# Forward pass of a twelve-stage network mixing feed-forward, recurrent and attention blocks

A Trainium2 kernel in Tile, and a series of changes to it. Each change is traced through the code, then its result is given.

The kernel runs the stages of `STAGES` over 256 rows, kept as two 128-row tiles `self.X[0]` and `self.X[1]`, and a dry run first records the order of all weight units. `prep` loads each unit by DMA and splits it into a high and a low part, and `mm3` adds three matmuls per product into PSUM banks of the tags `pj`, `pa` and `pb`, with 3, 3 and 2 slots. In `sparse`, twelve score banks pass through a software pipeline: `scores` and `exps` at step i, `turn` two steps later, `values` three steps later, `close` four steps after a group's last bank. `to_T` transposes a finished group into the quads `yq`, from which `out_part` multiplies by the output weights into `po`. Data dependencies are tracked by Tile, while `InOrder` keeps the matmul and vector streams of `sparse` in code order and `after` adds single order edges.

## The inputs

The reference program's inputs, by name, type and shape:

~~~text
x: float32 [1, 256, 1024]
positions: int32 [1, 256]
ffn_norm: float32 [2, 2, 1024]
ffn_w_gate: float32 [2, 2, 1024, 2816]
ffn_w_up: float32 [2, 2, 1024, 2816]
ffn_w_down: float32 [2, 2, 2816, 1024]
mix_norm: float32 [2, 1024]
hy_w_in: float32 [1, 1024, 5656]
hy_conv_w: float32 [1, 4, 1536]
hy_conv_b: float32 [1, 1536]
hy_dt_bias: float32 [1, 16]
hy_a_log: float32 [1, 16]
hy_d_skip: float32 [1, 16]
hy_ssd_norm: float32 [1, 1024]
hy_igate_bias: float32 [1, 4]
hy_fgate_bias: float32 [1, 4]
hy_mlstm_norm: float32 [1, 1024]
hy_w_out: float32 [1, 2048, 1024]
sa_w_in: float32 [1, 1024, 1736]
sa_q_norm: float32 [1, 64]
sa_k_norm: float32 [1, 64]
sa_w_out: float32 [1, 1024, 1024]
ffn1_norm_2: float32 [2, 1024]
ffn1_w1_2: float32 [2, 1024, 2816]
ffn1_w3_2: float32 [2, 1024, 2816]
ffn1_w2_2: float32 [2, 2816, 1024]
mix_norm_2: float32 [2, 1024]
w_in_2: float32 [2, 1024, 6752]
na_q_norm_2: float32 [2, 64]
na_k_norm_2: float32 [2, 64]
na_rpb_2: float32 [2, 8, 15, 31]
gla_gf_up_2: float32 [2, 16, 256]
gla_gf_bias_2: float32 [2, 256]
gla_gb_up_2: float32 [2, 16, 256]
gla_gb_bias_2: float32 [2, 256]
gla_out_norm_2: float32 [2, 128]
mla_cq_norm_2: float32 [2, 256]
mla_ckv_norm_2: float32 [2, 256]
mla_w_uq_2: float32 [2, 256, 768]
mla_w_ukv_2: float32 [2, 256, 1024]
mla_q_norm_2: float32 [2, 192]
mla_k_norm_2: float32 [2, 192]
w_br_na_2: float32 [2, 512, 1024]
w_br_gla_2: float32 [2, 512, 1024]
w_br_mla_2: float32 [2, 512, 1024]
w_out_2: float32 [2, 1024, 1024]
ffn2_norm_2: float32 [2, 1024]
ffn2_w1_2: float32 [2, 1024, 2816]
ffn2_w3_2: float32 [2, 1024, 2816]
ffn2_w2_2: float32 [2, 2816, 1024]
~~~

## The kernel

This version passes the check below. Parts that the changes do not touch are left out, as marked.

~~~python
from contextlib import ExitStack, nullcontext
import concourse.bass as bass
from concourse import mybir
F32 = mybir.dt.float32
F32R = mybir.dt.float32r
BF16 = mybir.dt.bfloat16
I32 = mybir.dt.int32
U32 = mybir.dt.uint32
AF = mybir.ActivationFunctionType
OP = mybir.AluOpType
AX = mybir.AxisListType
D = 1024
DFF = 2816
NB = DFF // 256
EPS = 1e-6
BIG = 2.0 ** 100
TAKEN = -3.4e38
C_ID, C_TRIU, C_ONES, C_CAUS, C_MF, C_MB, C_COS, C_SIN, C_INV = (
    0, 128, 256, 384, 512, 640, 768, 896, 1024)
NCONST = 1056
INV_FREQ_HEX = (
    "0000803f11f93f3f9af50f3f9be8d73e9be8a13e24d4723e8718363e778d083e"
# ... lines 23 to 26 left out
    def __getattr__(self, name):
        return self
    def __call__(self, *a, **k):
        return self
    def __getitem__(self, key):
        return self
class InOrder:
    def __init__(self, kern, eng):
        self.kern, self.eng, self.last = kern, eng, None
    def __getattr__(self, name):
        fn = getattr(self.eng, name)
        def call(*a, **k):
            with self.kern.after(self.last):
                self.last = fn(*a, **k)
            return self.last
        return call
STAGES = ["f0", "hy", "f1", "f2", "sa", "f3", "g0", "m0", "g1", "g2", "m1", "g3"]
class Kern:
    URGENT = 400
    NR, NHL, LOOK, NQ = 4, 5, 3, 5
    def __init__(self, nc, tc, A, out, stages, order, es):
# ... lines 48 to 57 left out
        P = self.pool
# ... lines 59 to 67 left out
    def pool(self, name, bufs, psum=None, es=None):
        kw = {"space": bass.MemoryType.PSUM} if psum else {}
        return (es or self.es).enter_context(
            self.tc.tile_pool(name=name, bufs=bufs, reuse_waits="tile", **kw))
    def t(self, pool, shape, tag, dt=F32, **kw):
        self.n += 1
        return pool.tile(list(shape), dt, name=f"{tag}_{self.n}", tag=tag, **kw)
    def small(self, shape, tag, dt=F32, **kw):
        return self.t(self.sm, shape, tag, dt, **kw)
    def pj(self):
        return self.t(self.psp, [128, 512], "pj", bufs=3)
    def pa(self):
        return self.t(self.psp, [128, 512], "pa", bufs=3)
    def pb(self):
        return self.t(self.psp, [128, 512], "pb", bufs=2)
    def four(self):
        return [[self.pj(), self.pj()], [self.pj(), self.pa()]]
    copy_pins, prep_pins, prep_pin = (), (), None
    loaded = None
    def pinned(self, pins, rest=None):
        return self.after(pins.pop(0) if pins else rest)
    def prep(self):
        nc = self.nc
        parts, kstep, w, slot, pool = self.order[len(self.made)]
        n = kstep * w
        r = self.t(self.rr, [128, 1024], "raw")
        rv = r[:, :n].rearrange("p (k n) -> p k n", n=w)
        off = 0
        for name, idx, k0, nk, c0, ncol in parts:
            src = self.A[name]
            for i in idx:
                src = src[i]
            src = src[k0 * 128:(k0 + nk) * 128, c0:c0 + ncol].rearrange("(k p) n -> p k n", p=128)
            with self.after(self.loaded):
                self.loaded = nc.sync.dma_start(rv[:, :, off:off + ncol], src)
            off += ncol
        if slot:
            h, l = (self.t(getattr(self, pool), [128, 1024], tag, F32R) for tag in slot)
        else:
            h, l = self.t(self.hh, [128, 1024], "wh", F32R), self.t(self.ll, [128, 1024], "wl", F32R)
        with self.pinned(() if slot else self.copy_pins):
            nc.scalar.activation(h[:, :n], r[:, :n], AF.Copy)
        name, _, k0, _, c0, _ = parts[0]
        eng = nc.gpsimd if self.on_pool(name, k0, c0) else nc.vector
        with self.pinned(() if slot else self.prep_pins, self.prep_pin):
            eng.tensor_tensor(l[:, :n], r[:, :n], h[:, :n].bitcast(F32), op=OP.subtract)
        self.made.append((h[:, :n].rearrange("p (k n) -> p k n", n=w), l[:, :n].rearrange("p (k n) -> p k n", n=w)))
        self.ring.append(not slot)
    def on_pool(self, name, k0, c0):
        return name == "sa_w_in" and c0 in (0, 512) or name == "sa_w_out" and k0 < 2
    def unit(self, *parts, slot=None, pool="phase"):
        u = (tuple(parts), parts[0][3], sum(p[5] for p in parts), slot, pool)
        if self.dry:
            if u not in self.index:
                self.index[u] = len(self.order)
                self.order.append(u)
            return Dry(), Dry()
        self.used = max(self.used, self.index[u] + 1)
        self.ahead(self.index[u] + 1)
        return self.made[self.index[u]]
    def ahead(self, upto):
        while len(self.made) < min(len(self.order), upto + self.LOOK):
            n = len(self.made)
            if self.hold is not None and self.order[n][3] is None and sum(self.ring[self.hold:n]) >= self.NHL:
                assert n >= upto
                return
            self.prep()
    def held(self):
        self.hold = self.used
    def mm3(self, out, a, b, start, stop, mm=None):
        mm = mm or self.nc.tensor.matmul
        mm(out, a[0], b[0], start=start, stop=False)
        mm(out, a[0], b[1], start=False, stop=False)
        return mm(out, a[1], b[0], start=False, stop=stop)
    def quad(self):
        return (self.t(self.hq, [128, 2, 4, 128], "qh", F32R), self.t(self.hq, [128, 2, 4, 128], "ql", F32R))
    def to_T(self, src, t, quad, n=4, bank=None, nc=None):
        nc = nc or self.nc
        p = (bank or self.pa)()
        for k in range(n):
            pe = nc.tensor.transpose(p[:, k * 128:(k + 1) * 128], src[:, k * 128:(k + 1) * 128], self.ident)
        pv = p[:, :n * 128].rearrange("p (k n) -> p k n", k=n)
        hv, lv = quad[0][:, t, 0:n, :], quad[1][:, t, 0:n, :]
        act = nc.scalar.activation(hv, pv, AF.Copy)
        dve = nc.vector.tensor_tensor(lv, pv, hv.bitcast(F32), op=OP.subtract)
        return pe, act, dve
    def kt(self, quads, k, t=None):
        q = quads[k // 4]
        t = slice(0, 2) if t is None else t
        return q[0][:, t, k % 4, :], q[1][:, t, k % 4, :]
    def rstd(self, ss, n, inv_n, tag, eps=EPS):
        nc = self.nc
        m = self.small([128, n], tag + "m")
        nc.vector.tensor_scalar(m, ss, inv_n, eps, op0=OP.mult, op1=OP.add)
        r = self.small([128, n], tag + "r")
        nc.gpsimd.tensor_tensor(r, m, self.mhalf[:, :n], op=OP.pow)
        return r
    def row(self, pool, src, n, tag, **kw):
        r = self.t(pool, [128, n], tag, **kw)
        self.nc.sync.dma_start(r, src.unsqueeze(0).to_broadcast([128, n]))
        return r
    def load_gain(self, j, first=None, src0=None):
# ... lines 170 to 172 left out
        A = self.A
# ... lines 174 to 191 left out
    def urgent(self):
        return self.tc.high_priority(offset=self.URGENT)
    def norm(self, t, late):
        nc = self.nc
        X = self.X[t]
        at = {"pe": [], "act": [], "dve": [], "xg": []}
        def factor():
            ss, m = self.small([128, 2], "ss"), self.small([128, 2], "nm")
# ... lines 200 to 207 left out
            r = self.small([128, 1], "nr")
            nc.gpsimd.tensor_tensor(r, m[:, 1:2], self.mhalf[:, :1], op=OP.pow)
            return r
        def rest(r):
            for j in range(2):
                s = slice(j * 512, j * 512 + 512)
                xg = self.t(self.nrm, [128, 512], "xg", bufs=2)
                if r is None:
                    g = nc.vector.tensor_tensor(xg, X[:, s], self.gain[:, s], op=OP.mult)
                else:
                    g = nc.vector.scalar_tensor_tensor(xg, X[:, s], r, self.gain[:, s], op0=OP.mult, op1=OP.mult)
                for e, i in zip(("pe", "act", "dve"), self.to_T(xg, t, self.hT[j])):
                    at[e].append(i)
                at["xg"].append(g)
        self.rs.pop(t, None)
        with self.urgent():
            if late:
                rest(None)
                self.rs[t] = factor()
            else:
                rest(factor())
        return at
    def after(self, pin):
        return self.tc.issue_after(pin.ins) if pin is not None and not self.dry else nullcontext()
    feed = ()
    def fed(self):
        pin, self.feed = (self.feed[0], self.feed[1:]) if self.feed else (None, ())
        return self.after(pin)
    def proj_nat(self, hT, nk, name, idx, cols, evac, first=False):
        w = sum(c[1] for c in cols)
        step = max(s for s in (1, 2, 4, 8) if s * w <= 1024 and nk % s == 0)
        p = [self.pj(), self.pj()]
        unit = lambda k0: self.unit(*[(name, idx, k0, step, c0, n) for c0, n in cols])
        def products(k0, u, t):
            for k in range(step):
                at = self.mm3(p[t][:, :w], self.kt(hT, k0 + k, t), (u[0][:, k, :], u[1][:, k, :]),
                              k0 + k == 0, k0 + k == nk - 1)
            return at
        if first:
            self.held()
            us = [(k0, unit(k0)) for k0 in range(0, nk, step)]
            at = None
            for t in range(2):
                with self.after(at):
                    for k0, u in us:
                        last = products(k0, u, t)
                at = last
                evac(t, p[t])
            self.hold = None
            return
        for k0 in range(0, nk, step):
            u = unit(k0)
            with self.fed():
                for t in range(2):
                    products(k0, u, t)
        for t in range(2):
            evac(t, p[t])
    def proj_chan(self, hT, nk, name, idx, cols, evac):
        w = sum(c[1] for c in cols)
        nf = (w + 127) // 128
        step = max(s for s in (1, 2, 4, 8) if s * w <= 1024 and nk % s == 0)
        p = [self.pj() for _ in range(nf)]
        for k0 in range(0, nk, step):
            u = self.unit(*[(name, idx, k0, step, c0, n) for c0, n in cols])
            with self.fed():
                for f in range(nf):
                    n = min(128, w - f * 128)
                    for k in range(step):
                        self.mm3(p[f][:n, :256].rearrange("p (t n) -> p t n", t=2), (u[0][:, k, f * 128:f * 128 + n], u[1][:, k, f * 128:f * 128 + n]),
                                 self.kt(hT, k0 + k), k0 + k == 0, k0 + k == nk - 1)
        for f in range(nf):
            evac(f, p[f])
    def out_proj(self, quads, name, idx, nk, finish, slots, scale=1.0):
        nc = self.nc
        p = self.four()
# ... lines 283 to 296 left out
        self.close(p, lambda t, j, n: products((t,), (j,), (range(late, half), range(half, nk))[n]), scale, finish)
    def close(self, p, products, scale, finish, copied=None):
        look, self.LOOK = self.LOOK, 0
        pins = [None] * 3
        for t in range(2):
            for j in range(2):
                with self.after(pins[j]):
                    products(t, j, 0)
                with self.after(pins[j + 1]):
                    last = products(t, j, 1)
                s = slice(j * 512, j * 512 + 512)
                with self.urgent():
                    x = self.nc.vector.scalar_tensor_tensor(self.X[t][:, s], p[t][j], scale, self.X[t][:, s], op0=OP.mult, op1=OP.add)
                if self.last:
                    self.nc.sync.dma_start(self.out[0][t * 128:t * 128 + 128, s], self.X[t][:, s])
                if self.last:
                    pins = [last] * 3
            at = finish(t)
            if t == 0:
                self.LOOK = look
                pins = [last] * 3
                if at and t in self.rs:
                    pins = [last, at["pe"][0], at["pe"][1]]
                    self.copy_pins = [copied, copied, at["act"][0]]
                    self.prep_pins = [at["xg"][1], at["xg"][1], at["dve"][1]]
                elif at:
                    self.copy_pins = [copied, at["sq"], at["sq"]]
                    self.prep_pins = [x, at["xg"][1], at["dve"][1]]
                self.ahead(self.used)
            elif at and t in self.rs:
                self.copy_pins = []
                self.prep_pins = [at["xg"][1], at["dve"][1]]
            elif at:
                self.copy_pins = [at["sq"]] * 2
                self.prep_pins = [at["xg"][1]] * 2
    def ffn(self, wg, wu, wd, idx, finish):
        nc = self.nc
        hT, rs = self.hT, dict(self.rs)
        with ExitStack() as es:
# ... lines 336 to 340 left out
            def gu(b):
                q = [self.pb(), self.pb()]
                G[b] = (self.t(pool, [128, 2, 2, 128], "gh", F32R, bufs=4), self.t(pool, [128, 2, 2, 128], "gl", F32R, bufs=4))
                unit = lambda k0: self.unit((wg, idx, k0, 2, b * 256, 256), (wu, idx, k0, 2, b * 256, 256))
                def products(k0, u, t):
                    for k in range(2):
                        at = self.mm3(q[t], self.kt(hT, k0 + k, t), (u[0][:, k, :], u[1][:, k, :]), k0 + k == 0, k0 + k == 7)
                    return at
                def gated(t):
                    sg = self.t(pool, [128, 256], "sg")
                    nc.scalar.activation(sg, q[t][:, :256], AF.Silu, scale=rs[t])
                    g = self.t(pool, [128, 256], "g")
                    nc.vector.scalar_tensor_tensor(g, q[t][:, 256:], rs[t], sg, op0=OP.mult, op1=OP.mult)
                    return self.to_T(g, t, G[b], n=2)
                if b in (0, NB - 1):
                    self.held()
                    us = [(k0, unit(k0)) for k0 in range(0, 8, 2)]
                    at = None
                    for t in range(2):
                        with self.after(at):
                            for k0, u in us:
                                last = products(k0, u, t)
                        at = last
                        chain = gated(t)
                    self.hold = None
                    if b:
                        self.gate_act = chain[1]
                else:
                    for k0 in range(0, 8, 2):
                        u = unit(k0)
                        for t in range(2):
                            products(k0, u, t)
                    for t in range(2):
                        gated(t)
            def down(b, ts, js=(0, 1)):
                for k in range(2):
                    if (b, k) not in us:
                        us[b, k] = self.unit((wd, idx, b * 2 + k, 1, 0, 1024), slot=late.get((b, k)))
                    u = us[b, k]
                    for t in ts:
                        lh = (G[b][0][:, t, k, :], G[b][1][:, t, k, :])
                        for j in js:
                            s = slice(j * 512, j * 512 + 512)
                            at = self.mm3(pd[t][j], lh, (u[0][:, 0, s], u[1][:, 0, s]),
                                          b == 0 and k == 0, b == NB - 1 and k == 1)
                return at
            for b in range(NB):
# ... lines 388 to 390 left out
                if 1 <= b < NB - 1:
                    down(b - 1, (0, 1))
            self.close(pd, lambda t, j, n: down(NB - 2 + n, (t,), (j,)), 0.5, finish, self.gate_act)
    def hybrid(self, finish):
        nc, A, hT = self.nc, self.A, self.hT
        es = ExitStack()
        pool = self.pool("hy", 1, es=es)
        T = lambda shape, tag, dt=F32, **kw: self.t(pool, shape, tag, dt, **kw)
        W = "hy_w_in"
# ... lines 400 to 433 left out
        def v_proj(j):
            def evv(t, p):
                dst, src = v1[t][:, 2 * j:2 * j + 2, 0:256], p.rearrange("p (h n) -> p h n", h=2)
                if t == 0:
                    nc.scalar.activation(dst, src, AF.Copy)
                else:
                    nc.vector.tensor_copy(dst, src)
            self.proj_nat(hT, 8, W, (0,), [(3600 + j * 512, 512)], evv, first=j == 0)
        def conv_proj(i):
            self.proj_chan(hT, 8, W, (0,), [(1024 + i * 256, 256)], conv(i))
        pre = T([128, 2, 24], "pre")
        def gates(f, p):
            g = T([24, 256], "gT")
            nc.scalar.activation(g, p[:24, :256], AF.Copy)
            q = self.pa()
            for t in range(2):
                nc.tensor.transpose(q[:, t * 24:t * 24 + 24], g[:, t * 128:t * 128 + 128], ident[:24, :24])
            nc.vector.tensor_tensor(pre, q[:, :48].rearrange("p (t n) -> p t n", t=2),
                                    b24.unsqueeze(1).to_broadcast([128, 2, 24]), op=OP.add)
# ... lines 453 to 483 left out
        def states():
            q = self.pa()
            for g in range(2):
                nc.tensor.transpose(q[:, g * 128:g * 128 + 128], bct[:, g, 0:128], ident)
            nc.scalar.activation(bn, q[:, :256].rearrange("p (g n) -> p g n", g=2), AF.Copy)
        def ssd(c):
# ... lines 490 to 506 left out
            for g in range(2):
                gs = slice(g * 512, g * 512 + 512)
                yp = self.pa()
                for hg in range(2):
                    row = self.pa()
                    L = T([128, 4, 128], "L", bufs=2)
# ... lines 513 to 536 left out
        def q_proj(i):
            def evq(f, p):
                nc.scalar.activation(qT[:, i * 2 + f, :], p[:, :256], AF.Copy, scale=128.0 ** -0.5)
            self.proj_chan(hT, 8, W, (0,), [(2576 + i * 256, 256)], evq)
        def k_proj(i):
            def evk(f, p):
                nc.vector.tensor_copy(kT[:, i * 2 + f, :], p[:, :256])
            self.proj_chan(hT, 8, W, (0,), [(3088 + i * 256, 256)], evk)
# ... lines 545 to 656 left out
    def attention(self, T, banks, scores, vals, dv, y, bank, obank, ahead, late):
# ... lines 658 to 661 left out
        def first(k):
# ... lines 663 to 665 left out
            S, E = scores(t, hs)
# ... lines 667 to 671 left out
        def second(k):
            t, hs = banks[k]
            E = Es.pop(k).rearrange("p h n -> p (h n)")
# ... lines 675 to 677 left out
            PT = T([128, 4, 128], "sPT", bufs=2)
# ... lines 679 to 686 left out
            for j, h in enumerate(hs):
                for b in range(2):
                    at["V", k] = nc.tensor.matmul(acc[t][:, h * dv:h * dv + dv], PT[:, j * 2 + b, :], vals(b, h), start=b == 0, stop=b == 1)
        def close(t):
            rs = den[t][:, :n]
            nc.vector.reciprocal(rs, rs)
            on = T([128, 512], "sE", bufs=2)
            nc.vector.tensor_tensor(hv(on), hv(acc[t]), rs.unsqueeze(2).to_broadcast([128, n, dv]), op=OP.mult)
            self.to_T(on, t, y)
# ... lines 696 to 706 left out
    def rope_tables(self):
# ... lines 708 to 710 left out
        T = lambda shape, tag, dt=F32: self.t(pool, shape, tag, dt)
        C = lambda shape, tag, dt=F32: self.t(self.sa_out, shape, tag, dt)
# ... lines 713 to 726 left out
        MAGIC = 1.5 * 2.0 ** 23
# ... lines 728 to 750 left out
        def gained(name, scale, tag):
            g = self.row(pool, A[name][0], 64, "gn")
            a, b = C([128, 2, 64], tag + "a"), C([128, 2, 64], tag + "b")
            nc.vector.scalar_tensor_tensor(a, cs2, scale, g.unsqueeze(1).to_broadcast([128, 2, 64]), op0=OP.mult, op1=OP.mult)
            for o in (0, 32):
                nc.vector.scalar_tensor_tensor(b[:, :, o:o + 32], sn2[:, :, o:o + 32], scale,
                                               g[:, 32 - o:64 - o].unsqueeze(1).to_broadcast([128, 2, 32]),
                                               op0=OP.mult, op1=OP.mult)
            return a, b
        qa, qb = gained("sa_q_norm", 0.125, "qn")
        ka, kb = gained("sa_k_norm", 1.0, "kn")
        self.tables = maskid, cs2, sn2, qa, qb, ka, kb, cz, cm
        es.close()
    def sa_in(self, j):
        slot = (f"lh{j}", f"ll{j}") if j < 3 else None
        if j < 2:
            return self.unit(("sa_w_in", (0,), j * 4, 4, 1664, 72), ("sa_w_in", (0,), j * 4, 4, 1024, 128), slot=slot, pool="sa_out")
        return self.unit(("sa_w_in", (0,), j * 2 - 4, 2, 1152, 512), slot=slot, pool="sa_out")
    def sa_w_out(self, k):
        slot = (f"lh{k - 5}", f"ll{k - 5}") if k > 4 else None
        return self.unit(("sa_w_out", (0,), k, 1, 0, 1024), slot=slot, pool="sa_out")
    def sparse(self, finish):
        A, hT = self.A, self.hT
        es = ExitStack()
        pool = self.pool("sa", 1, es=es)
        T = lambda shape, tag, dt=F32, **kw: self.t(pool, shape, tag, dt, **kw)
        ident = self.ident
        maskid, cs2, sn2, qa, qb, ka, kb, cz, cm = self.tables
        hv = lambda ap: ap.rearrange("p (h n) -> p h n", n=64)
        at = {}
        class nc:
            tensor, vector = InOrder(self, self.nc.tensor), InOrder(self, self.nc.vector)
            scalar, gpsimd = self.nc.scalar, self.nc.gpsimd
        mm, V = nc.tensor.matmul, nc.vector
        kz = T([128, 2, 2, 256], "kz")
        nc.gpsimd.memset(kz[64:128, :, 0, :], 0.0)
        nc.gpsimd.memset(kz[0:64, :, 1, :], 0.0)
        qiT = T([128, 2, 4, 128], "qiT")
        v = T([128, 2, 64], "v")
        wi = T([128, 2, 8], "wi")
        qT = T([128, 2, 8, 128], "qT")
        def rope(out, x, a, b, H, copies=1, r=None):
            tmp = T([128, 512], "rt", bufs=2)[:, :H * 64]
            half = lambda ap: ap.rearrange("p h (o n) -> p h o n", o=2)
            wide = lambda ap: ap.unsqueeze(1).to_broadcast([128, H, 64])
            if r is None:
                V.tensor_tensor(half(hv(tmp)), half(hv(x))[:, :, ::-1, :], half(wide(b)), op=OP.mult)
                V.tensor_tensor(hv(x), hv(x), wide(a), op=OP.mult)
            else:
                V.scalar_tensor_tensor(half(hv(tmp)), half(hv(x))[:, :, ::-1, :], r, half(wide(b)), op0=OP.mult, op1=OP.mult)
                V.scalar_tensor_tensor(hv(x), hv(x), r, wide(a), op0=OP.mult, op1=OP.mult)
            two = lambda ap: ap.unsqueeze(1).to_broadcast([128, copies, H * 64])
            return V.tensor_tensor(out, two(x), two(tmp), op=OP.add)
        def transp(src, n, bank=None):
            q = (bank or self.pb)()
            for k in range(n):
                nc.tensor.transpose(q[:, k * 128:k * 128 + 128], src[:, k * 128:k * 128 + 128], ident)
            return q
        def products(p, us, step, w, t, ks):
            for k in ks:
                h, l = us[k // step]
                self.mm3(p[:, :w], self.kt(hT, k, t), (h[:, k % step, :], l[:, k % step, :]), k == 0, k == 7, mm)
# ... lines 813 to 826 left out
        def key(t, i, p, r):
            o = T([128, 128], f"ko{i}", bufs=2)
            ov = o.rearrange("p (d n) -> p d n", d=2)
            if i == 0:
                rope(ov, p[:, 0:64], cs2[:, t, :], sn2[:, t, :], 1, 2)
            else:
                rope(ov, p[:, 72:136], ka[:, t, :], kb[:, t, :], 1, 2, r)
            return o
        def key_T(t, i, o):
            q = transp(o, 1, self.pa)
            for d in range(2):
                b = slice(d * 64, d * 64 + 64)
                nc.scalar.activation(kz[b, i, d, t * 128:t * 128 + 128], q[b, 0:128], AF.Copy)
        def wide(t, p, a, b):
            o = T([128, 512], "qo", bufs=3)
            rope(o.unsqueeze(1), p, a[:, t, :], b[:, t, :], 8)
            return o
        def wide_T(dst, o, bank=None):
            q = transp(o, 4, bank)
            nc.scalar.activation(dst, q.rearrange("p (k n) -> p k n", k=4), AF.Copy)
        mb = [T([128, 128 * (t + 1)], f"mb{t}", BF16) for t in range(2)]
        sc = [T([128, 128 * (t + 1)], f"sc{t}") for t in range(2)]
        def index_scores(t):
            nk = 128 * (t + 1)
            hn = 4 // (t + 1)
            qs = []
            for h0 in range(0, 8, hn):
                q = (self.pa if h0 < 6 else self.pb)()
                for j in range(0, hn, 2):
                    mm(q[:, j * nk:j * nk + 2 * nk].rearrange("p (d n) -> p d n", d=2),
                       qiT[:, t, (h0 + j) // 2, :], kz[:, 0, :, 0:nk], start=True, stop=True)
                nc.scalar.activation(q, q, AF.Relu)
                qs.append(q)
            return qs
        def weigh(t, qs):
            nk = 128 * (t + 1)
            hn = 4 // (t + 1)
            for h in range(8):
                V.scalar_tensor_tensor(sc[t], qs[h // hn][:, h % hn * nk:h % hn * nk + nk], wi[:, t, h:h + 1],
                                       cz[:, 256 - nk:] if h == 0 else sc[t], op0=OP.mult, op1=OP.add)
        def top(t, rounds):
            for n in rounds:
                m8 = self.small([128, 8], "m8")
                V.max(m8, sc[t])
                V.match_replace(sc[t], m8, sc[t], TAKEN)
            if n == 7:
                at["mb", t] = V.scalar_tensor_tensor(mb[t], sc[t], -3.2e38, cm[:, 256 - 128 * (t + 1):], op0=OP.is_gt, op1=OP.subtract)
        qr = {}
        def q_square(t, p):
            sq = T([128, 512], "on", bufs=2)
            nc.scalar.activation(sq, p, AF.Square)
            return sq
        def q_norm(t, j, sq):
            ss = self.small([128, 8], "qss")
            V.tensor_reduce(ss, hv(sq), axis=AX.X, op=OP.add)
            m = self.small([128, 8], "qm")
            V.tensor_scalar(m, ss, 1.0 / 64, EPS, op0=OP.mult, op1=OP.add)
            qr[t, j] = T([128, 8], f"qr{t}{j}")
            nc.gpsimd.tensor_tensor(qr[t, j], m, self.mhalf[:, :8], op=OP.pow)
        def q_units(j):
            self.held()
            us = [self.unit(("sa_w_in", (0,), k, 2, j * 512, 512)) for k in range(0, 8, 2)]
            self.hold = None
            return us
        yq = [self.quad(), self.quad()]
        acc, den = {}, {}
        banks = [(t, g, h0) for t, g in ((0, 0), (0, 1), (1, 0), (1, 1)) for h0 in range(0, 8, 4 // (t + 1))]
        Ss, Es, PTs = {}, {}, {}
        def scores(i):
            t, g, h0 = banks[i]
            nk = 128 * (t + 1)
            hn = 4 // (t + 1)
            S = Ss[i] = self.pa()
            Sv = S.rearrange("p (j n) -> p j n", j=hn)
            mm(Sv, maskid, mb[t].unsqueeze(1).to_broadcast([128, hn, nk]), start=True, stop=False)
            for j in range(0, hn, 2):
                mm(Sv[:, j:j + 2, :], qT[:, t, g * 4 + (h0 + j) // 2, :], kz[:, 1, :, 0:nk], start=False, stop=j + 2 == hn)
        def exps(i):
            t, g, h0 = banks[i]
            nk = 128 * (t + 1)
            hn = 4 // (t + 1)
            Sv = Ss[i].rearrange("p (j n) -> p j n", j=hn)
            if h0 == 0:
                den[t, g] = T([128, 8], "rs", bufs=2)
            r = qr[t, g]
            nm = self.small([128, hn], "snm", bufs=4)
            V.tensor_reduce(nm, Sv, axis=AX.X, op=OP.max, negate=True)
            at["nm", i] = V.tensor_tensor(nm, nm, r[:, h0:h0 + hn], op=OP.mult)
            E = Es[i] = T([128, 512], "sE", bufs=3)
            for j in range(hn):
                nc.scalar.activation(E[:, j * nk:j * nk + nk], Sv[:, j, :], AF.Exp, bias=nm[:, j:j + 1], scale=r[:, h0 + j:h0 + j + 1],
                                     accum_out=den[t, g][:, h0 + j:h0 + j + 1])
        def turn(i):
            q, E = Ss.pop(i), Es.pop(i)
            for b in range(4):
                nc.tensor.transpose(q[:, b * 128:b * 128 + 128], E[:, b * 128:b * 128 + 128], ident)
            PT = PTs[i] = T([128, 4, 128], "sPT", bufs=2)
            if i % 2:
                V.tensor_copy(PT, q.rearrange("p (b n) -> p b n", b=4))
            else:
                nc.scalar.activation(PT, q.rearrange("p (b n) -> p b n", b=4), AF.Copy)
        def values(i):
            t, g, h0 = banks[i]
            PT = PTs.pop(i)
            if h0 == 0:
                acc[t, g] = self.pb()
            for n in range(4):
                h, b = h0 + n // (t + 1), n % (t + 1)
                mm(acc[t, g][:, h * 64:h * 64 + 64], PT[:, n, :], v[:, b, :], start=b == 0, stop=b == t)
        def close(t, g):
            on = T([128, 512], "on", bufs=2)
            rs = den[t, g]
            V.reciprocal(rs, rs)
            V.tensor_tensor(hv(on), hv(acc[t, g]), rs.unsqueeze(2).to_broadcast([128, 8, 64]), op=OP.mult)
            return on
        po = {}
        def out_part(t, ks, js=(0, 1)):
            for k in ks:
                u = self.sa_w_out(k)
                for j in js:
                    s = slice(j * 512, j * 512 + 512)
                    last = self.mm3(po[t][j], self.kt(yq, k, t), (u[0][:, 0, s], u[1][:, 0, s]), k == 0, k == 7, mm)
            return last
        def residual(t, j):
            s = slice(j * 512, j * 512 + 512)
            with self.urgent():
                self.nc.vector.tensor_tensor(self.X[t][:, s], po[t][j], self.X[t][:, s], op=OP.add)
        self.prep_pins = []
        look, self.LOOK = self.LOOK, 0
        self.held()
        us = [self.sa_in(j) for j in range(6)]
        with self.urgent():
            p0, r = self.pj(), {}
            products(p0, us[:2], 4, 200, 0, range(8))
            r[0] = kv_norm(0, p0)
            i0 = self.pj()
            products(i0, us[2:], 2, 512, 0, range(8))
            key_T(0, 0, key(0, 0, p0, None))
            p1 = self.pj()
            products(p1, us[:2], 4, 200, 1, range(8))
            r[1] = kv_norm(1, p1)
            wide_T(qiT[:, 0], wide(0, i0, cs2, sn2))
            o = key(0, 1, p0, r[0])
            i1 = self.pj()
            products(i1, us[2:], 2, 512, 1, range(0, 2))
            o2 = key(1, 0, p1, None)
# ... lines 973 to 981 left out
        with self.urgent():
            q00 = self.pj()
            products(q00, us, 2, 512, 0, range(0, 4))
            wide_T(qiT[:, 1], wide(1, i1, cs2, sn2))
            o2 = key(1, 1, p1, r[1])
            top(0, range(8))
# ... lines 988 to 991 left out
            weigh(1, qs)
            q01 = self.pj()
            products(q01, us, 2, 512, 1, range(0, 5))
            wide_T(qT[:, 0, 0:4], wide(0, q00, qa, qb))
            q_norm(0, 0, s00)
            key_T(0, 1, o)
            key_T(1, 1, o2)
            products(q01, us, 2, 512, 1, range(5, 8))
            s01 = q_square(1, q01)
            top(1, range(0, 3))
            o01 = wide(1, q01, qa, qb)
            q_norm(1, 0, s01)
        us = q_units(1)
        with self.urgent():
            q10 = self.pj()
            products(q10, us, 2, 512, 0, range(0, 6))
            wide_T(qT[:, 1, 0:4], o01)
            products(q10, us, 2, 512, 0, range(6, 8))
            s10 = q_square(0, q10)
            top(1, range(3, 6))
            scores(0)
            exps(0)
            scores(1)
            o10 = wide(0, q10, qa, qb)
            q_norm(0, 1, s10)
            exps(1)
            q11 = self.pj()
            products(q11, us, 2, 512, 1, range(0, 5))
            wide_T(qT[:, 0, 4:8], o10)
            products(q11, us, 2, 512, 1, range(5, 8))
            s11 = q_square(1, q11)
            top(1, range(6, 8))
            o11 = wide(1, q11, qa, qb)
            q_norm(1, 1, s11)
        self.phase = pool
        self.prep_pin = at["mb", 1]
        ons = {}
        n = len(banks)
        ending = {max(i for i in range(n) if banks[i][:2] == x): x for x in ((0, 0), (0, 1), (1, 0), (1, 1))}
        for i in range(2, n + 4):
            if i == 4:
                wide_T(qT[:, 1, 4:8], o11)
            if i - 2 < n:
                turn(i - 2)
            if i == 7:
                po[0] = [self.pj(), self.pj()]
            if 7 <= i < 15:
                out_part(0, [i - 7])
            if 0 <= i - 3 < n:
                values(i - 3)
            if i - 4 in ending:
                x = ending[i - 4]
                on = close(*x)
                if x == (1, 1):
                    residual(0, 0)
                    residual(0, 1)
                    at0 = finish(0)
                    po[1] = [self.pj(), self.pa()]
                    out_part(1, range(0, 3))
                    self.to_T(on, x[0], yq[x[1]], bank=self.pb, nc=nc)
                else:
                    ons[i + 1] = on, x
            if i in ons:
                on, x = ons.pop(i)
                self.to_T(on, x[0], yq[x[1]], bank=self.pj if x[0] == 0 else self.pb, nc=nc)
            if i < n:
                scores(i)
                exps(i)
                if i < 8:
                    self.prep_pins = [at["nm", i]]
                    self.LOOK = 0
                    self.ahead(len(self.made) + 1)
                    self.LOOK = look
        last = out_part(1, [3, 4])
        self.prep_pin = None
        if at0:
            self.copy_pins = [None, None, at0["act"][0]]
            self.prep_pins = [at0["xg"][1], at0["xg"][1], at0["dve"][1]]
        self.ahead(self.used)
        for j in range(2):
            out_part(1, (5, 6, 7), (j,))
            residual(1, j)
        at1 = finish(1)
        self.copy_pins = []
        self.prep_pins = [at1["xg"][1], at1["dve"][1]] if at1 else []
        es.close()
    def mixer2(self, i, finish):
        nc, A, hT = self.nc, self.A, self.hT
        es = ExitStack()
        pool = self.pool("m2", 1, es=es)
        T = lambda shape, tag, dt=F32, **kw: self.t(pool, shape, tag, dt, **kw)
        g2 = lambda: T([128, 512], "g2", bufs=3)
        ident = self.ident
        W = "w_in_2"
        hv = lambda ap, n=64: ap.rearrange("p (h n) -> p h n", n=n)
        col = lambda ap: ap.unsqueeze(1)
# ... lines 1088 to 1099 left out
        gup = T([128, 512], "gup")
        nc.gpsimd.memset(gup[64:96, :], 0.0)
        gb = T([128, 4], "gb")
        for d, s in enumerate(("gf", "gb")):
            nc.sync.dma_start(gup[64 + d * 16:80 + d * 16, d * 256:d * 256 + 256], A[f"gla_{s}_up_2"][i])
            nc.sync.dma_start(gb[:, d * 2:d * 2 + 2], A[f"gla_{s}_bias_2"][i].rearrange("(f p) -> p f", p=128))
        rst = T([128, 256], "rst")
        nc.gpsimd.memset(rst, 1.0)
        nc.gpsimd.memset(hv(rst)[:, :, 0:1], 0.0)
        naT = [T([128, 4, 256], "naq"), T([128, 4, 256], "nak")]
        nav = T([128, 2, 512], "nav")
# ... lines 1111 to 1140 left out
        def na_att():
            self.attention(T, [(t, hs) for t in range(2) for hs in na_heads], na_scores,
                           lambda b, h: nav[:, b, h * 64:h * 64 + 64], 64, yna, self.pa, self.pa, 0, 0)
# ... lines 1144 to 1146 left out
        def rope(out, x, t, H):
            tmp = T([128, 2, 64], "rt", bufs=2)[:, :H, :]
            cs = self.c[:, C_COS + t * 64:C_COS + t * 64 + 64]
            sn = self.c[:, C_SIN + t * 64:C_SIN + t * 64 + 64]
            for o in (0, 32):
                nc.gpsimd.tensor_tensor(tmp[:, :, o:o + 32], x[:, :, 32 - o:64 - o],
                                        col(sn[:, o:o + 32]).to_broadcast([128, H, 32]), op=OP.mult)
            nc.vector.tensor_tensor(out, x, col(cs).to_broadcast([128, H, 64]), op=OP.mult)
            nc.vector.tensor_tensor(out, out, tmp, op=OP.add)
# ... lines 1156 to 1166 left out
        def low_proj():
            self.proj_chan(hT, 8, W, (i,), [(3616, 64), (3072, 32)], ev_low)
        gq, gk = T([128, 2, 256], "gq"), T([128, 2, 256], "gk")
        def ev_gq(f, p):
            nc.scalar.activation(gq[:, f, :], p[:, :256], AF.Copy, scale=0.125)
        def ev_gk(f, p):
            nc.vector.tensor_copy(gk[:, f, :], p[:, :256])
        gv = T([128, 2, 512], "gv")
        gs = T([128, 2, 512], "gs")
        def ev_gr(t, p):
            y = gs[:, t, :]
            nc.scalar.activation(y, p, AF.Tanh, scale=0.5)
            nc.vector.scalar_tensor_tensor(y, y, 1.0, p, op0=OP.add, op1=OP.mult)
            nc.gpsimd.tensor_tensor(hv(y, 128), hv(y, 128), col(grow).to_broadcast([128, 4, 128]), op=OP.mult)
        def gqk_proj():
            self.proj_chan(hT, 8, W, (i,), [(1536, 256)], ev_gq)
            self.proj_chan(hT, 8, W, (i,), [(1792, 256)], ev_gk)
        def gv_proj():
            self.proj_nat(hT, 8, W, (i,), [(2048, 512)], lambda t, p: nc.vector.tensor_copy(gv[:, t, :], p))
        def gr_proj():
            self.proj_nat(hT, 8, W, (i,), [(2560, 512)], ev_gr)
# ... lines 1188 to 1199 left out
        def c_proj():
            self.proj_nat(hT, 8, W, (i,), [(3104, 512)], ev_c)
# ... lines 1202 to 1290 left out
        def gate(n, b):
            g = th[n, b] = {}
            def ev_g(t, p):
                g[t] = T([128, 512], "th", bufs=4)
                nc.scalar.activation(g[t], p, AF.Tanh, scale=0.5)
            self.proj_nat(hT, 8, W, (i,), [(3680 + b * 1024 + n * 512, 512)], ev_g)
# ... lines 1297 to 1299 left out
        def put(t, half, nope, rp, dst):
            q = self.pa()
            for k in range(2):
                nc.tensor.transpose(q[:, k * 128:k * 128 + 128], nope(k), ident)
            nc.tensor.transpose(q[:, 256:384], rp, ident)
            nc.scalar.activation(dst[:, half, :, t * 128:t * 128 + 128], hv(q[:, :384], 128), AF.Copy)
# ... lines 1306 to 1340 left out
        def mla_scores(t, hs):
            q = self.pa()
            ts = slice(t * 128, t * 128 + 128)
            for j, h in enumerate(hs):
                out = q[:, j * 256:j * 256 + 256]
                b = slice(h % 2 * 64, h % 2 * 64 + 64)
                nc.tensor.matmul(out, mq[:, h // 2, h % 2, ts], mk[:, h // 2, h % 2, :], start=True, stop=False)
                nc.tensor.matmul(out, mq[b, h // 2, 2, ts], mk[b, h // 2, 2, :], start=False, stop=True)
            return hv(q, 256), T([128, 512], "sE", bufs=2).rearrange("p (h n) -> p h n", h=2)
        def mla_att():
            self.attention(T, [(t, hs) for t in range(2) for hs in ([0, 2], [1, 3])], mla_scores,
                           lambda b, h: mv[:, b, h * 128:h * 128 + 128], 128, ymla, self.pa, self.pa, 1, 0)
# ... lines 1353 to 1420 left out
    def run(self):
        nc = self.nc
        self.rs = {}
        self.setup()
        def finish(t, j):
            if j + 1 < len(self.stages):
                if t == 0:
                    self.load_gain(j + 1)
                return self.norm(t, self.stages[j + 1][0] in "fg")
# ... lines 1430 to 1450 left out
def build(nc, tc, A, out, stages=STAGES):
    order = []
    with ExitStack() as es:
        dry = Kern(Dry(), DryCtx(), DryMap(), Dry(), stages, None, es)
        dry.run()
        order = dry.order
    with ExitStack() as es:
        Kern(nc, tc, A, out, stages, order, es).run()
class DryMap(dict):
    def __missing__(self, key):
        return Dry()
class DryCtx:
    def high_priority(self, offset=None):
        return nullcontext()
    def issue_after(self, ins):
        return nullcontext()
    def tile_pool(self, **kw):
        return nullcontext(Dry())
# ... lines 1469 to 1499 left out
_SKIP = ("hy_conv_w", "hy_conv_b", "na_rpb_2")
def kernel(**inputs):
# ... lines 1502 to 1509 left out
    for name, a in data.items():
        arrays[f"in_{name}"] = a
        A[name] = nc.dram_tensor(f"in_{name}", a.shape, mybir.dt.from_np(a.dtype), kind="ExternalInput").ap()
    out = nc.dram_tensor("out_y", (1, 256, D), F32, kind="ExternalOutput").ap()
# ... lines 1514 to 1518 left out
~~~

## The check

Each version is built for the chip and then run in the instruction-level simulator with its race detector on. The run must end, and the outputs must be finite and agree with the reference within bounds. A version can fail by a data race (a PSUM bank conflict among them), a semaphore race, a deadlock, NaN or inf, wrong values, a read of memory that it has not written, or a refusal by the build. The simulator fills memory that was never written with NaN and refuses most reads of bytes that still belong to an earlier tile. Tile gives a tile its slot at its first write; tiles of one tag take their slots in the order in which the code first writes them, while other ready work may be reordered; a deadlock over slots is found when the kernel is built.

## Change 1, to the kernel above

~~~diff
--- before.py
+++ after.py
@@ -1033,10 +1033,10 @@
                 wide_T(qT[:, 1, 4:8], o11)
             if i - 2 < n:
                 turn(i - 2)
-            if i == 7:
+            if i == 6:
                 po[0] = [self.pj(), self.pj()]
-            if 7 <= i < 15:
-                out_part(0, [i - 7])
+            if 6 <= i < 14:
+                out_part(0, [i - 6])
             if 0 <= i - 3 < n:
                 values(i - 3)
             if i - 4 in ending:
~~~

The change allocates `po[0]` at `i == 6` instead of `i == 7` and issues each `out_part(0, ...)` product one loop iteration earlier. Two things are to be checked: whether `self.to_T` has written each part of `yq` for `t = 0` before the `out_part(0, [i - 6])` that reads it, and whether the three `pj` slots cover `po[0]` together with the `to_T` banks taken while it is live.

`banks` lists (0, 0) as entries 0 and 1 and (0, 1) as entries 2 and 3, so `ending` has the keys 1 and 3 for them. `close(0, 0)` runs at i = 5 and files `ons[6]`; `close(0, 1)` runs at i = 7 and files `ons[8]`. Within one iteration the `out_part` call stands above `if i in ons:`. At i = 6, `out_part(0, [0])` is therefore traced first. `self.kt(yq, k, t)` picks `yq[0]`, and the first matmul of `mm3` reads `a[0]`, its `qh` tile.

The first `to_T` into `yq[0]` stands lower in that same iteration. At the read the tile has no write, hence no slot and no writer to wait for, and the bytes belong to an earlier `qh` tile. A chip would multiply stale data.

The other parts are in order: k = 4 falls at i = 10, after the `to_T` of i = 8. For `pj`, `po[0]` takes two slots and the `to_T` banks of i = 6 and i = 8 share the third in turn. The run stops at the read of `yq[0]`.

Verdict: it reads memory that it has not written, or goes out of bounds.

Result: the version read memory that it had not written, or went out of bounds.

~~~text
RuntimeError: Attempt to read data for sbuf tensor qh_1500_7066 (id: 1248) accessed memory that's potentially conflicting with
  - qh_763_3750 (line 74, 
~~~

## Change 2, to the kernel above

~~~diff
--- before.py
+++ after.py
@@ -230,6 +230,7 @@
     def after(self, pin):
         return self.tc.issue_after(pin.ins) if pin is not None and not self.dry else nullcontext()
     feed = ()
+    lead = None
     def fed(self):
         pin, self.feed = (self.feed[0], self.feed[1:]) if self.feed else (None, ())
         return self.after(pin)
@@ -355,7 +356,7 @@
                 if b in (0, NB - 1):
                     self.held()
                     us = [(k0, unit(k0)) for k0 in range(0, 8, 2)]
-                    at = None
+                    at, self.lead = self.lead, None
                     for t in range(2):
                         with self.after(at):
                             for k0, u in us:
@@ -950,7 +951,7 @@
         def residual(t, j):
             s = slice(j * 512, j * 512 + 512)
             with self.urgent():
-                self.nc.vector.tensor_tensor(self.X[t][:, s], po[t][j], self.X[t][:, s], op=OP.add)
+                V.tensor_tensor(self.X[t][:, s], po[t][j], self.X[t][:, s], op=OP.add)
         self.prep_pins = []
         look, self.LOOK = self.LOOK, 0
         self.held()
@@ -1047,8 +1048,8 @@
                     residual(0, 1)
                     at0 = finish(0)
                     po[1] = [self.pj(), self.pa()]
-                    out_part(1, range(0, 3))
-                    self.to_T(on, x[0], yq[x[1]], bank=self.pb, nc=nc)
+                    out_part(1, [0])
+                    turned = self.to_T(on, x[0], yq[x[1]], bank=self.pb, nc=nc)
                 else:
                     ons[i + 1] = on, x
             if i in ons:
@@ -1062,14 +1063,12 @@
                     self.LOOK = 0
                     self.ahead(len(self.made) + 1)
                     self.LOOK = look
-        last = out_part(1, [3, 4])
+        out_part(1, range(1, 5))
         self.prep_pin = None
-        if at0:
-            self.copy_pins = [None, None, at0["act"][0]]
-            self.prep_pins = [at0["xg"][1], at0["xg"][1], at0["dve"][1]]
+        self.copy_pins, self.prep_pins = [turned[1]] * 3, [turned[2]] * 3
         self.ahead(self.used)
         for j in range(2):
-            out_part(1, (5, 6, 7), (j,))
+            self.lead = out_part(1, (5, 6, 7), (j,))
             residual(1, j)
         at1 = finish(1)
         self.copy_pins = []
~~~

The change puts `residual` on the ordered vector chain, moves two `out_part` products behind the last `to_T`, sets the pins for later weight preparation to `turned`, and starts the next `gu(0)` behind `self.lead`. Two things are to be checked: whether the order edges from `V`, `turned` and `self.lead` form no cycle with data waits, and whether `wh` and `wl` slots come free without waiting on the copies that need them.

`InOrder` puts each instruction behind `self.last`, one traced earlier on its engine. On `V` the tail is `close(1, 1)`, `residual(0, 0)`, `residual(0, 1)`, the subtraction of `to_T`, then `residual(1, j)`. `close(1, 1)` needs `values(11)` and `residual(0, j)` needs `out_part(0, [7])`, both from i = 14. On the matmul chain k = 4 is the first to read what `turned` writes, and the transposes stand before it. `self.lead` is the last matmul of k = 7; `gu(0)` points back to it and clears it. Every edge and data wait points to earlier code, so no cycle forms, and 0, 1 to 4, 5 to 7 cover each k once.

Units 5 to 7 have their own `lh`/`ll` tags; units 0 to 4 sit in the ring. With `LOOK` at 3, i = 12 to 14 already prepare three further ring units, so `self.ahead(self.used)` adds none. Their copies wait for `out_part(1, ...)` to finish with older units. Those matmuls read none of the new units, and `nc.scalar` carries no chain that would put `turned[1]` behind a waiting copy.

Verdict: it passes the check.

Result: the version passed the check.

## Change 3, on top of change 2

~~~diff
--- before.py
+++ after.py
@@ -883,7 +883,7 @@
             m = self.small([128, 8], "qm")
             V.tensor_scalar(m, ss, 1.0 / 64, EPS, op0=OP.mult, op1=OP.add)
             qr[t, j] = T([128, 8], f"qr{t}{j}")
-            nc.gpsimd.tensor_tensor(qr[t, j], m, self.mhalf[:, :8], op=OP.pow)
+            at["qr", t, j] = nc.gpsimd.tensor_tensor(qr[t, j], m, self.mhalf[:, :8], op=OP.pow)
         def q_units(j):
             self.held()
             us = [self.unit(("sa_w_in", (0,), k, 2, j * 512, 512)) for k in range(0, 8, 2)]
@@ -891,7 +891,7 @@
             return us
         yq = [self.quad(), self.quad()]
         acc, den = {}, {}
-        banks = [(t, g, h0) for t, g in ((0, 0), (0, 1), (1, 0), (1, 1)) for h0 in range(0, 8, 4 // (t + 1))]
+        banks = [(t, g, h0) for t, g in ((0, 0), (1, 0), (0, 1), (1, 1)) for h0 in range(0, 8, 4 // (t + 1))]
         Ss, Es, PTs = {}, {}, {}
         def scores(i):
             t, g, h0 = banks[i]
~~~

The change records the `qr` instruction in `at` and reorders `banks` so that `(1, 0)` precedes `(0, 1)`. Two things are to be checked: whether `to_T` writes `yq[1]` for `t = 0` before `out_part(0, [4])` reads it, and whether the two-slot tags `pb` and `rs` still free a slot for every `acc` and `den` tile in the new order.

In the new order (0, 0) is entries 0 and 1, (1, 0) is 2 to 5, (0, 1) is 6 and 7, (1, 1) is 8 to 11. `ending` then has (0, 1) at 7, so `close(0, 1)` runs at i = 11 and its `to_T` at i = 12 through `ons`. `out_part(0, [i - 7])` still reaches k = 4 at i = 11, above that `close`. `self.kt(yq, 4, 0)` picks `yq[1]`, and `mm3` reads its `qh` tile first.

No `to_T` into `yq[1]` precedes this: (0, 1) writes it at i = 12 and (1, 1) at i = 15. The tile has no slot and the matmul no writer to wait for, so it reads bytes that belong to an earlier `qh` tile. A chip would read stale data too.

The two-slot tags hold. `den[0, 1]` at i = 6 follows `close(0, 0)` at i = 5, and `den[1, 1]` waits for `close(1, 0)`, which needs no exponential of `exps(8)`. In `pb`, `acc[0, 1]` at i = 9 takes the slot of `acc[0, 0]`, and `acc[1, 1]` at i = 11 follows the i = 10 `to_T`.

Verdict: it reads memory that it has not written, or goes out of bounds.

Result: the version read memory that it had not written, or went out of bounds.

~~~text
RuntimeError: Attempt to read data for sbuf tensor qh_1502_7068 (id: 1250) accessed memory that's potentially conflicting with
  - qh_1096_5299 (line 74, 
~~~

## Change 4, to the kernel above

~~~diff
--- before.py
+++ after.py
@@ -1053,7 +1053,7 @@
                     ons[i + 1] = on, x
             if i in ons:
                 on, x = ons.pop(i)
-                self.to_T(on, x[0], yq[x[1]], bank=self.pj if x[0] == 0 else self.pb, nc=nc)
+                self.to_T(on, x[0], yq[x[1]], bank=self.pj if x == (0, 0) else self.pb, nc=nc)
             if i < n:
                 scores(i)
                 exps(i)
~~~

The change makes the `to_T` of `(0, 1)` take its PSUM bank from `pb` instead of `pj`, leaving `pj` to `(0, 0)` alone. Two things are to be checked: whether a `pb` slot is free for that `to_T` once `close(0, 1)` has read `acc[0, 1]`, and whether `acc[1, 1]` and the later `to_T` banks still obtain `pb` slots without a circular wait.

`pb` has `bufs=2`. In the loop its tiles are first written by `values(0)` at i = 3 (`acc[0, 0]`), `wide_T` at i = 4, `values(2)` at i = 5 (`acc[0, 1]`), `values(4)` at i = 7 (`acc[1, 0]`), and now `to_T` at i = 8. `acc[0, 1]` takes the slot that `wide_T` leaves, and `acc[1, 0]` the one that `close(0, 0)` leaves at i = 5. `close(0, 1)` at i = 7 is the last reader of `acc[0, 1]`, and its result is also the `to_T` input. So one slot is free for the transposes once the data they need exists.

`acc[1, 1]` starts with `values(8)` at i = 11 and needs that slot back after the copy and the subtraction of the i = 8 `to_T`. Both are traced earlier and need only the transposes and earlier `V` work. The `to_T` of (1, 0) at i = 12 follows `close(1, 0)` at i = 11, and that of (1, 1) at i = 15 follows `close(1, 1)`. Each slot wait points to earlier code, so none closes a circle. `pj` merely serves one tile fewer.

Verdict: it passes the check.

Result: the version passed the check.

## Change 5, to the kernel above

~~~diff
--- before.py
+++ after.py
@@ -1047,8 +1047,8 @@
                     residual(0, 1)
                     at0 = finish(0)
                     po[1] = [self.pj(), self.pa()]
-                    out_part(1, range(0, 3))
-                    self.to_T(on, x[0], yq[x[1]], bank=self.pb, nc=nc)
+                    out_part(1, [0])
+                    turned = self.to_T(on, x[0], yq[x[1]], bank=self.pb, nc=nc)
                 else:
                     ons[i + 1] = on, x
             if i in ons:
~~~

The change shortens the `out_part(1, range(0, 3))` call to `out_part(1, [0])` and keeps the result of the following `to_T` in `turned`. Two things are to be checked: whether the `out_part(1, ...)` calls together add every `k` from 0 to 7 into `po[1]` exactly once, and whether the `wh` and `wl` slots of the `sa_w_out` units are released in time for the next stage's weights.

For t = 1 the calls are now `out_part(1, [0])`, then `last = out_part(1, [3, 4])`, then `out_part(1, (5, 6, 7), (j,))` for each j. Together they visit k = 0, 3, 4, 5, 6, 7. No line visits k = 1 or k = 2; for t = 0, `i - 7` runs through all eight. Each k covers 128 channels of `yq`, so 256 of the 1024 channels, heads 2 to 5 of the first group, never enter `po[1]`.

Nothing flags the gap. `k == 0` still opens each bank and `k == 7` still ends it, so the sums are finite and every byte read was written. `residual(1, j)` adds the short sums to `self.X[1]`, rows 128 to 255, and the following stages carry the error to the output.

The `wh` and `wl` tiles of units 1 and 2 now have their last readers in `out_part(0, [1])` and `out_part(0, [2])` at i = 8 and i = 9, so their slots come free sooner and block nobody. `turned` is only stored. The kernel builds and runs to its end with wrong values.

Verdict: it gives wrong values.

Result: the version gave wrong values.

~~~text
output 0 (1, 256, 1024): relative error 1.023e+00 (under 2e-2 is asked for); farthest at (0, 233, 342): -17.178138732910156 for 22.565673828125
~~~

## Change 6, on top of change 2

~~~diff
--- before.py
+++ after.py
@@ -1063,12 +1063,25 @@
                     self.LOOK = 0
                     self.ahead(len(self.made) + 1)
                     self.LOOK = look
-        out_part(1, range(1, 5))
+            if i == 3:
+                o10 = wide(0, q10, qa, qb)
+                q_norm(0, 1, s10)
+            if i == 5:
+                o11 = wide(1, q11, qa, qb)
+                q_norm(1, 1, s11)
+        on = close(1, 1)
+        residual(0, 0)
+        residual(0, 1)
+        finish(0)
+        po[1] = [self.pj(), self.pa()]
+        out_part(1, [3, 0])
+        turned = self.to_T(on, 1, yq[1], bank=self.pb, nc=nc)
+        out_part(1, [1, 2, 4, 5])
         self.prep_pin = None
         self.copy_pins, self.prep_pins = [turned[1]] * 3, [turned[2]] * 3
         self.ahead(self.used)
         for j in range(2):
-            self.lead = out_part(1, (5, 6, 7), (j,))
+            self.lead = out_part(1, (6, 7), (j,))
             residual(1, j)
         at1 = finish(1)
         self.copy_pins = []
~~~

The change adds `wide` and `q_norm` calls at `i == 3` and `i == 5`, and after the loop adds `close(1, 1)`, both `residual(0, ...)` calls, `finish(0)`, a `po[1]` allocation and reordered `out_part(1, ...)` calls. Two things are to be checked: whether the in-place updates of `den[1, 1]` and `self.X[0]` each happen exactly once, and whether the `k == 0` matmul is the first into each `po[1]` bank.

`ending` still holds 11 for (1, 1), so at i = 15 the loop already runs `close(1, 1)`, both `residual(0, j)`, `finish(0)` and a `po[1]` allocation. The added lines run them again. `V.reciprocal(rs, rs)` turns `den[1, 1]` back into the sum, and `po[0]` is added to `self.X[0]` twice. These are wrong values, but they stop nothing while the run goes on.

The added `po[1] = [self.pj(), self.pa()]` makes two fresh tiles, and `out_part(1, [3, 0])` visits k = 3 first. `mm3` gets `k == 0` as `start`, so the first matmul into the new `pj` tile has `start` False. It accumulates, which reads a tile that no instruction has written; its bank was last filled by an earlier `pj` tile. The simulator refuses that read, before any comparison of outputs.

The chip would be wrong here as well: the Trainium skill's page "PSUM — Partial Sum Buffer" states that a `first_mm` matmul overwrites its outputs, so the following k = 0 matmul would discard the k = 3 product.

Verdict: it reads memory that it has not written, or goes out of bounds.

Result: the version read memory that it had not written, or went out of bounds.

~~~text
RuntimeError: Attempt to read data for psum tensor pj_1753_8070 (id: 310) accessed memory that's potentially conflicting with
  - pj_1735_8016 (line 74, 
~~~

## Change 7, on top of change 2

~~~diff
--- before.py
+++ after.py
@@ -114,7 +114,7 @@
         self.made.append((h[:, :n].rearrange("p (k n) -> p k n", n=w), l[:, :n].rearrange("p (k n) -> p k n", n=w)))
         self.ring.append(not slot)
     def on_pool(self, name, k0, c0):
-        return name == "sa_w_in" and c0 in (0, 512) or name == "sa_w_out" and k0 < 2
+        return name == "sa_w_in" and (c0 == 512 or c0 == 0 and k0 > 3) or name == "sa_w_out" and k0 < 3
     def unit(self, *parts, slot=None, pool="phase"):
         u = (tuple(parts), parts[0][3], sum(p[5] for p in parts), slot, pool)
         if self.dry:
@@ -768,7 +768,7 @@
             return self.unit(("sa_w_in", (0,), j * 4, 4, 1664, 72), ("sa_w_in", (0,), j * 4, 4, 1024, 128), slot=slot, pool="sa_out")
         return self.unit(("sa_w_in", (0,), j * 2 - 4, 2, 1152, 512), slot=slot, pool="sa_out")
     def sa_w_out(self, k):
-        slot = (f"lh{k - 5}", f"ll{k - 5}") if k > 4 else None
+        slot = (f"lh{k}", f"ll{k}") if k < 3 else None
         return self.unit(("sa_w_out", (0,), k, 1, 0, 1024), slot=slot, pool="sa_out")
     def sparse(self, finish):
         A, hT = self.A, self.hT
~~~

The change gives `sa_w_out` units 0 to 2, instead of 5 to 7, the `lh`/`ll` slots, and alters which weight subtractions `on_pool` sends to GpSimd. Two things are to be checked: whether the `sa_in` products have finished with `lh0` to `lh2` and `ll0` to `ll2` before reuse, and whether the `wh`/`wl` ring can hold units 3 to 7 until `out_part(1, ...)` without a deadlock.

`sa_in` gives units 0 to 2 the tags `lh0` to `lh2` and `ll0` to `ll2`. Units 0 and 1 are read by `products(p0, us[:2], ...)` and `products(p1, us[:2], ...)`; unit 2 is `us[2:][0]`, read for k = 0 and 1 of `i0` and `i1`. All these matmuls stand before the loop. `sa_w_out(0)` to `sa_w_out(2)` are prepared in `q_units(1)`, before the loop, and a write into a shared tag waits for the release after the last reader. That wait points only to earlier code. The `on_pool` edit changes the engine of a subtraction, and its operands stay tracked.

Units 3 to 7 are five ring units, equal to `NHL`. Their slots come from units read before the loop. By i = 14 three more ring units are prepared, at i = 7, 13 and 14, whose copies wait until `out_part(1, ...)` has read k = 3, 4 and 5. Those matmuls need `yq`, `po[1]` and finished units, none of the waiting ones. The copy in `to_T` is on the unchained `nc.scalar`, so it can pass a waiting copy, and no circle closes.

Verdict: it passes the check.

Result: the version passed the check.
